# S5 output row stores: the last channel tile's DRAM scratch write moves from the Scalar queue to the SP queue

A Trainium2 kernel in raw Bass, reviewed for correctness before it was run.

## The reference

~~~python
import math
import jax
import jax.numpy as jnp
from jax import lax
import numpy as np
D_MODEL = 1024
BATCH = 1
SEQ = 2048
DEPTH = 1
DEC_BATCH = 8
DEC_SEQ = 4
PAST_LEN = 16384
PAGE_SIZE = 128
S5_WIDTH = D_MODEL // 2
S5_GROUP = 16
S5_GROUPS = S5_WIDTH // S5_GROUP
S5_STATE = 64
GLA_HEADS = 4
GLA_KEY_WIDTH = D_MODEL // 4
GLA_VAL_WIDTH = D_MODEL // 2
GLA_DK = GLA_KEY_WIDTH // GLA_HEADS
GLA_DV = GLA_VAL_WIDTH // GLA_HEADS
GLA_GATE_RANK = 16
GLA_TAU = 16.0
GLA_CHUNK = 64
D_FF = 4 * D_MODEL
EPS = 1e-6
OFF_U = 0
OFF_Q = OFF_U + S5_WIDTH
OFF_K = OFF_Q + GLA_KEY_WIDTH
OFF_V = OFF_K + GLA_KEY_WIDTH
OFF_R = OFF_V + GLA_VAL_WIDTH
OFF_A = OFF_R + GLA_VAL_WIDTH
OFF_GS = OFF_A + GLA_GATE_RANK
OFF_GG = OFF_GS + D_MODEL
IN_WIDTH = OFF_GG + D_MODEL
kernel_name = "s5_gla_gated_hybrid_step"
def rmsnorm(x, g):
    xf = x.astype(jnp.float32)
    y = xf * lax.rsqrt(jnp.mean(xf * xf, axis=-1, keepdims=True) + EPS) * g.astype(jnp.float32)
    return y.astype(x.dtype)
def _complex_combine(e1, e2):
    a1r, a1i, b1r, b1i = e1
    a2r, a2i, b2r, b2i = e2
    return (a2r * a1r - a2i * a1i,
            a2r * a1i + a2i * a1r,
            a2r * b1r - a2i * b1i + b2r,
            a2r * b1i + a2i * b1r + b2i)
def s5_mixer(u, x0_re, x0_im, lam_re, lam_im, log_dt, b_re, b_im, c_re, c_im, d_skip):
    n, l, _ = u.shape
    ug = u.astype(jnp.float32).reshape(n, l, S5_GROUPS, S5_GROUP)
    dt = jnp.exp(log_dt.astype(jnp.float32))[:, None]
    lr = jnp.minimum(lam_re.astype(jnp.float32), -1e-4)
    li = lam_im.astype(jnp.float32)
    mag = jnp.exp(lr * dt)
    ar = mag * jnp.cos(li * dt)
    ai = mag * jnp.sin(li * dt)
    den = lr * lr + li * li
    fr = ((ar - 1.0) * lr + ai * li) / den
    fi = (ai * lr - (ar - 1.0) * li) / den
    br = b_re.astype(jnp.float32)
    bi = b_im.astype(jnp.float32)
    bb_r = fr[:, :, None] * br - fi[:, :, None] * bi
    bb_i = fr[:, :, None] * bi + fi[:, :, None] * br
    bu_r = jnp.einsum('nlgh,gph->nlgp', ug, bb_r)
    bu_i = jnp.einsum('nlgh,gph->nlgp', ug, bb_i)
    x0r = x0_re.astype(jnp.float32)
    x0i = x0_im.astype(jnp.float32)
    bu_r = bu_r.at[:, 0].add(ar * x0r - ai * x0i)
    bu_i = bu_i.at[:, 0].add(ar * x0i + ai * x0r)
    a_r = jnp.broadcast_to(ar, bu_r.shape)
    a_i = jnp.broadcast_to(ai, bu_i.shape)
    _, _, xs_r, xs_i = lax.associative_scan(_complex_combine, (a_r, a_i, bu_r, bu_i), axis=1)
    y = (jnp.einsum('nlgp,ghp->nlgh', xs_r, c_re.astype(jnp.float32))
         - jnp.einsum('nlgp,ghp->nlgh', xs_i, c_im.astype(jnp.float32))
         + d_skip.astype(jnp.float32) * ug)
    y = y.reshape(n, l, S5_WIDTH).astype(u.dtype)
    return y, xs_r[:, -1].astype(x0_re.dtype), xs_i[:, -1].astype(x0_im.dtype)
def gla_mixer(q, k, v, glog, s0):
    n, l = q.shape[0], q.shape[1]
    c = min(GLA_CHUNK, l)
    nc = -(-l // c)
    pad = nc * c - l
    def prep(a):
        a = jnp.pad(a.astype(jnp.float32), ((0, 0), (0, pad), (0, 0), (0, 0)))
        a = a.reshape(n, nc, c, a.shape[2], a.shape[3])
        return jnp.transpose(a, (1, 0, 3, 2, 4))
    qs, ks, vs, gs = prep(q), prep(k), prep(v), prep(glog)
    mask = jnp.tril(jnp.ones((c, c), dtype=bool))[None, None, :, :, None]
    def step(s, inp):
        qc, kc, vc, gc = inp
        b = jnp.cumsum(gc, axis=2)
        o_inter = jnp.einsum('nhcd,nhde->nhce', qc * jnp.exp(b), s)
        diff = b[:, :, :, None, :] - b[:, :, None, :, :]
        dec = jnp.exp(jnp.where(mask, diff, -jnp.inf))
        att = jnp.einsum('nhid,nhjd,nhijd->nhij', qc, kc, dec)
        o_intra = jnp.einsum('nhij,nhje->nhie', att, vc)
        b_last = b[:, :, -1:, :]
        s_new = (jnp.exp(b_last[:, :, 0, :])[..., None] * s
                 + jnp.einsum('nhcd,nhce->nhde', kc * jnp.exp(b_last - b), vc))
        return s_new, o_inter + o_intra
    s_fin, outs = lax.scan(step, s0.astype(jnp.float32), (qs, ks, vs, gs))
    o = jnp.transpose(outs, (1, 0, 3, 2, 4)).reshape(n, nc * c, GLA_HEADS, GLA_DV)[:, :l]
    return o, s_fin.astype(s0.dtype)
def hybrid_layer(x, s5_re0, s5_im0, gla_s0,
                 g_mix, w_in, lam_re, lam_im, log_dt, b_re, b_im, c_re, c_im, d_skip,
                 w_s5_glu, w_gate_up, b_gate, g_gla_norm, w_s5_br, w_gla_br, w_out,
                 g_ffn, w_ff1, w_ff2, g_final):
    n, l, _ = x.shape
    h = rmsnorm(x, g_mix)
    z = h @ w_in
    u = z[..., OFF_U:OFF_Q]
    q = z[..., OFF_Q:OFF_K].reshape(n, l, GLA_HEADS, GLA_DK) * (GLA_DK ** -0.5)
    k = z[..., OFF_K:OFF_V].reshape(n, l, GLA_HEADS, GLA_DK)
    v = z[..., OFF_V:OFF_R].reshape(n, l, GLA_HEADS, GLA_DV)
    r = z[..., OFF_R:OFF_A]
    a_low = z[..., OFF_A:OFF_GS]
    gate_s5 = z[..., OFF_GS:OFF_GG]
    gate_gla = z[..., OFF_GG:IN_WIDTH]
    y5, s5_re, s5_im = s5_mixer(u, s5_re0, s5_im0, lam_re, lam_im, log_dt,
                                b_re, b_im, c_re, c_im, d_skip)
    z5 = jax.nn.gelu(y5)
    o5 = z5 * jax.nn.sigmoid(z5 @ w_s5_glu)
    glog = (jax.nn.log_sigmoid((a_low @ w_gate_up + b_gate).astype(jnp.float32)) / GLA_TAU)
    glog = glog.reshape(n, l, GLA_HEADS, GLA_DK)
    og, gla_s = gla_mixer(q, k, v, glog, gla_s0)
    og = og * lax.rsqrt(jnp.mean(og * og, axis=-1, keepdims=True) + EPS) * g_gla_norm.astype(jnp.float32)
    og = og.reshape(n, l, GLA_VAL_WIDTH).astype(x.dtype) * jax.nn.silu(r)
    merged = jax.nn.sigmoid(gate_s5) * (o5 @ w_s5_br) + jax.nn.sigmoid(gate_gla) * (og @ w_gla_br)
    x = x + merged @ w_out
    h2 = rmsnorm(x, g_ffn)
    x = x + jnp.square(jax.nn.relu(h2 @ w_ff1)) @ w_ff2
    return rmsnorm(x, g_final), s5_re, s5_im, gla_s
def setup_inputs(seed: int = 0) -> dict:
    key = jax.random.key(seed)
    ks = jax.random.split(key, 32)
    f32 = jnp.float32
    nrm = lambda i, shape, scale: jax.random.normal(ks[i], shape, f32) * scale
    n_idx = jnp.arange(S5_STATE, dtype=f32)[None, :]
    return {
        "x_prompt": nrm(0, (BATCH, SEQ, D_MODEL), 1.0),
        "x_sample": nrm(1, (DEC_BATCH, DEC_SEQ, D_MODEL), 1.0),
        "state_s5_re": nrm(2, (DEC_BATCH, S5_GROUPS, S5_STATE), 1.0),
        "state_s5_im": nrm(3, (DEC_BATCH, S5_GROUPS, S5_STATE), 1.0),
        "state_gla": nrm(4, (DEC_BATCH, GLA_HEADS, GLA_DK, GLA_DV), 0.5),
        "g_mix": 1.0 + nrm(5, (D_MODEL,), 0.02),
        "w_in": nrm(6, (D_MODEL, IN_WIDTH), D_MODEL ** -0.5),
        "lam_re": -0.5 + nrm(7, (S5_GROUPS, S5_STATE), 0.01),
        "lam_im": jnp.pi * n_idx + nrm(8, (S5_GROUPS, S5_STATE), 0.01),
        "log_dt": jax.random.uniform(ks[9], (S5_GROUPS,), f32, math.log(1e-3), math.log(1e-1)),
        "b_re": nrm(10, (S5_GROUPS, S5_STATE, S5_GROUP), (2.0 * S5_GROUP) ** -0.5),
        "b_im": nrm(11, (S5_GROUPS, S5_STATE, S5_GROUP), (2.0 * S5_GROUP) ** -0.5),
        "c_re": nrm(12, (S5_GROUPS, S5_GROUP, S5_STATE), (2.0 * S5_STATE) ** -0.5),
        "c_im": nrm(13, (S5_GROUPS, S5_GROUP, S5_STATE), (2.0 * S5_STATE) ** -0.5),
        "d_skip": nrm(14, (S5_GROUPS, S5_GROUP), 1.0),
        "w_s5_glu": nrm(15, (S5_WIDTH, S5_WIDTH), S5_WIDTH ** -0.5),
        "w_gate_up": nrm(16, (GLA_GATE_RANK, GLA_KEY_WIDTH), GLA_GATE_RANK ** -0.5),
        "b_gate": nrm(17, (GLA_KEY_WIDTH,), 0.01),
        "g_gla_norm": 1.0 + nrm(18, (GLA_DV,), 0.02),
        "w_s5_br": nrm(19, (S5_WIDTH, D_MODEL), S5_WIDTH ** -0.5),
        "w_gla_br": nrm(20, (GLA_VAL_WIDTH, D_MODEL), GLA_VAL_WIDTH ** -0.5),
        "w_out": nrm(21, (D_MODEL, D_MODEL), D_MODEL ** -0.5),
        "g_ffn": 1.0 + nrm(22, (D_MODEL,), 0.02),
        "w_ff1": nrm(23, (D_MODEL, D_FF), D_MODEL ** -0.5),
        "w_ff2": nrm(24, (D_FF, D_MODEL), D_FF ** -0.5),
        "g_final": 1.0 + nrm(25, (D_MODEL,), 0.02),
    }
def reference(x_prompt, x_sample, state_s5_re, state_s5_im, state_gla,
              g_mix, w_in, lam_re, lam_im, log_dt, b_re, b_im, c_re, c_im, d_skip,
              w_s5_glu, w_gate_up, b_gate, g_gla_norm, w_s5_br, w_gla_br, w_out,
              g_ffn, w_ff1, w_ff2, g_final):
    weights = (g_mix, w_in, lam_re, lam_im, log_dt, b_re, b_im, c_re, c_im, d_skip,
               w_s5_glu, w_gate_up, b_gate, g_gla_norm, w_s5_br, w_gla_br, w_out,
               g_ffn, w_ff1, w_ff2, g_final)
    p_re0 = jnp.zeros((x_prompt.shape[0], S5_GROUPS, S5_STATE), state_s5_re.dtype)
    p_im0 = jnp.zeros((x_prompt.shape[0], S5_GROUPS, S5_STATE), state_s5_im.dtype)
    p_gla0 = jnp.zeros((x_prompt.shape[0], GLA_HEADS, GLA_DK, GLA_DV), state_gla.dtype)
    y_prompt = x_prompt
    y_sample = x_sample
    for _ in range(DEPTH):
        y_prompt, p_re, p_im, p_gla = hybrid_layer(y_prompt, p_re0, p_im0, p_gla0, *weights)
        y_sample, s_re, s_im, s_gla = hybrid_layer(y_sample, state_s5_re, state_s5_im, state_gla, *weights)
    return (y_prompt, y_sample, p_re, p_im, p_gla, s_re, s_im, s_gla)
_drawn_inputs = setup_inputs
def setup_inputs(seed=0):
    import zlib
    import numpy as np
    out = dict(_drawn_inputs(seed))
    spreads = {}
    factors = {'lam_re': 4.161, 'b_gate': 8.0, 'g_gla_norm': 8.0, 'g_ffn': 3.249, 'g_final': 2.777}
    for name, (base, spread) in spreads.items():
        noise = np.random.default_rng([zlib.crc32(name.encode()), seed]).standard_normal(out[name].shape)
        drawn = base * np.exp(spread * noise) if base else spread * noise
        out[name] = jnp.asarray(drawn.astype(out[name].dtype))
    for name, factor in factors.items():
        out[name] = (out[name] * factor).astype(out[name].dtype)
    return out
~~~

## The kernel before

This version passed the check below.

Parts that the change does not touch are left out, as marked.

~~~python
from contextlib import ExitStack
import concourse.bass as bass
import numpy as np
from concourse import mybir
F32 = mybir.dt.float32
F32R = mybir.dt.float32r
U8 = mybir.dt.uint8
ALU = mybir.AluOpType
ACT = mybir.ActivationFunctionType
P = 128
D_MODEL = 1024
SEQ = 2048
DEC_BATCH, DEC_SEQ = 8, 4
S5_WIDTH, S5_GROUP, S5_GROUPS, S5_STATE = 512, 16, 32, 64
HEADS, DK, DV = 4, 64, 128
RANK = 16
TAU = 16.0
D_FF = 4096
EPS = 1e-6
HALVES = 2
TP = SEQ // HALVES
DS = DEC_BATCH // HALVES
DT = DS * DEC_SEQ
N = TP + DT
QS = DEC_BATCH
QT = QS * DEC_SEQ
NT = [TP, TP + QT]
W = NT[1]
BLK = [[(0, 512), (512, 512)], [(0, 352), (352, 352), (704, 352)]]
NB = [len(blocks) for blocks in BLK]
WIDE = [blocks[0][1] for blocks in BLK]
KT_D = D_MODEL // P
KT_S = S5_WIDTH // P
WB = 4 * P
RING = 4
RAW = 2
J = 8
PAIRS = S5_GROUPS // 2
NC = TP // J
UC = [NC, NC + 2 * QS]
YC = [NC, NC + QS]
EC = NC + 2
C_T, C_PR, C_PI, C_QR, C_QI, C_EC, C_ES = 0, 256, 384, 512, 640, 768, 768 + EC
C_W = 768 + 2 * EC
X_PIECE = 2
CR = 4
C = 128
CHUNKS = TP // C
STEPS = [CHUNKS, CHUNKS + 1]
LEVELS = [64, 32, 16, 8, 4, 2, 1]
NL = len(LEVELS)
DEC_LEVELS = [l for l, s in enumerate(LEVELS) if 2 * s <= DEC_SEQ]
DEC_W = QS // 2 * 2 * DV
DE_K, DE_Q = NL * 2 * C, (NL + 1) * 2 * C
DE_W = (NL + 2) * 2 * C
IT_A = 0
IT_GLU = IT_A + 6
IT_M1 = IT_GLU + 1
IT_R = IT_M1 + 6
IT_M2 = IT_R + 2
IT_OUT = IT_M2 + 6
IT_FF = IT_OUT + 4
ITERS = IT_FF + 32
FF_GROUPS = D_FF // (4 * P)
D_JOBS = ([("bg", m) for m in range(4)] + [("glu", m) for m in range(4)] + [("bg", 4), ("bg", 5)]
          + [("bs", 0), ("bg", 6), ("bs", 1), ("bg", 7)] + [("bs", m) for m in range(2, 8)])
JOBS = ([("k", m) for m in range(2)] + [("u", m) for m in range(4)] + [("v", m) for m in range(4)]
        + [("gs", m) for m in range(8)] + [("r", m) for m in range(4)] + [("gg", m) for m in range(8)] + D_JOBS)
JOB = {job: j for j, job in enumerate(JOBS)}
GATES_BACK = {2: ("gg", 2), 3: ("gs", 0), 4: ("gg", 4), 5: ("gs", 2), 6: ("gg", 6), 7: ("gs", 4), 8: ("gs", 6)}
BANK_USES = [n * len(JOBS) // 2 for n in NB]
BANK_BASE = [0, BANK_USES[0]]
DENSE_BASE = [0, (NB[0] - 1) * len(JOBS)]
JOB_AT = {"k": (IT_A * RING + 12, 2, 2), "u": (IT_A * RING, 2, 2), "v": (IT_A * RING + 16, 2, 2),
# ... lines 75 to 79 left out
LOADS = [IT_A * RING + 8 + x for x in range(4)]
JOB_FIRST = []
# ... lines 82 to 87 left out
HALF_BLOCKS = ITERS * RING
B_JOBS = [("gs", m) for m in range(1, 8)] + [("r", m) for m in range(4)]
B_EACH = [[(3, 1, 1), (3, 1, 2)] * (CHUNKS // 2), [(4, 2, 2)] * CHUNKS + [(2, 0, 0)]]
C_JOBS = [("gg", m) for m in range(1, 8)]
C_EACH = [[4, 2, 1, 2, 2, 2, 1, 2, 2, 1, 2, 1, 3, 2, 1, 0], [5, 2, 2, 3, 2, 3, 2, 3, 2, 3, 2, 2, 4, 4, 3, 0]]
# ... lines 93 to 104 left out
PARTS = [2 * HEADS, 2 * HEADS + 1]
PARTS_BASE = [0, PARTS[0]]
OG_HIGH = [11, 11, 12, 12]
RT = 8 * W
A_H, A_H1, A_O, A_Z, A_M = 0, RT, 2 * RT, 3 * RT, 4 * RT
A_G = 5 * RT
A_E, E_W = A_G + 2 * W, 1096
A_END = A_E + E_W
REGIONS = [("h0", A_H, RT), ("h1", A_H1, RT), ("o", A_O, RT), ("z", A_Z, RT), ("m", A_M, RT),
           ("g", A_G, 2 * W), ("e", A_E, E_W)]
X_HI = [A_H, A_Z]
X_LO = [A_H1, A_O]
QKV = [A_Z, A_H1]
WORK = [A_M, A_H]
SIDE = [A_O, A_M]
S_WA, S_WH, S_WL = 0, 1024, 2048
S_LOW, S_GT = 3072, [3072 + W, 0]
S_UP = [5184, 5184 + J * UC[1]]
S_STAGE = [6336, 6336 + W]
S_R3 = 5280
S_DE = [0, DE_W]
S_ATT = 2 * DE_W
S_S0, S_KTM, S_QM = DE_W, [S_STAGE[1], 0], S_ATT + HEADS * QT
S_Y, S_YM = 0, [W, J * YC[1]]
S_T, S_W = [4352 + 130 * q for q in range(4)], [4352 + 520 + 130 * q for q in range(2)]
S_TMP = 4352
S_SMALL = 7488
W_R = S5_GROUPS * UC[1]
Q_V = 4 * W
C_SLOT = [C_W * r for r in range(CR)]
E_VTS = A_E
E_ST = [A_E + HEADS * DV + 2 * YC[1] * x for x in range(2)]
E_JUNK, E_MS = E_ST[0], E_ST[1] + 2 * YC[1]
E_NORM = A_E
E_TH, E_TT, E_SIN, E_SINH, E_COS = (A_E + 144 * x for x in range(5))
E_PRR, E_PIR = A_E + 720, A_E + 848
B_C, B_BB, B_TMP, B_CBD, B_K, B_SKIP = (A_Z + Q_V + x for x in (0, 1024, 1536, 2560, 3584, 2048))
P_STAGE = [A_O, A_Z + Q_V]
T_STAGE = A_M + 4096
E_SHIFT = A_M + 8192
ANGLES = 9
SETS = {"q": (1, 1), "gate": (1, 1), "out": (4, 4), "ff": (48, 48)}
SET_BASE, SET_TOTAL = {}, [0, 0]
for _name in SETS:
    SET_BASE[_name] = tuple(SET_TOTAL)
    SET_TOTAL = [a + b for a, b in zip(SET_TOTAL, SETS[_name])]
NORM = [{"x": 0, "ffn": 1, "y": 3}, {"x": 2, "ffn": 4, "y": 5}]
NORM_HALF = [0, 0, 1, 0, 1, 1]
SUM_BASE = [sum(NB[h] for h in NORM_HALF[:n]) for n in range(len(NORM_HALF) + 1)]
NORM_USED = [{"ffn": 0, "y": 6}, {"ffn": 12}]
SP_X, SP_OG, SP_Z5, SP_O5, SP_MG, SP_H2, SP_ALL = 0, 8, 12, 16, 20, 28, 36
V_MIX, V_FFN, V_FIN, V_BG, V_GLA, V_SEQ = 0, 8, 16, 24, 26, 27
V_ALL = V_SEQ + DS
MAGIC = 12582912.0
# ... lines 159 to 169 left out
class Arena:
# ... lines 171 to 177 left out
    def __getitem__(self, key):
        rows, span = key
        tensor, start = self.find(span.start)
        return tensor[rows, span.start - start:span.stop - start]
    def at(self, col, offset, n):
        tensor, start = self.find(col)
        return tensor[:, bass.ds(col - start + offset, n)]
def build(nc, xT, wpack, wa, wgu_d, vec_d, ident_d, masks_d, dmask_d, s5small, b_d, c_d, cbd_d, dcol_d,
          s5dec_d, gladec_d, yT, s5_prompt, gla_prompt, s5_dec_out, gla_dec_out):
    u_dram = [nc.dram_tensor(f"u_scratch{h}", (KT_S, P, J, UC[h]), F32, kind="Internal").ap() for h in range(HALVES)]
    y_dram = [nc.dram_tensor(f"y_scratch{h}", (KT_S, P, J, YC[h]), F32, kind="Internal").ap() for h in range(HALVES)]
    c_dram = nc.dram_tensor("s5_constants", (PAIRS, P, C_W), F32, kind="Internal").ap()
    gs_dram = nc.dram_tensor("gate_s5_scratch", (KT_D, P, W), F32, kind="Internal").ap()
    gg_dram = nc.dram_tensor("gate_gla_scratch", (KT_D, P, W), F32, kind="Internal").ap()
    with ExitStack() as ctx:
# ... lines 193 to 197 left out
        def sb(name, shape, dt=F32):
            return ctx.enter_context(nc.sbuf_tensor(name, shape, dt))
        def sem(name):
            return ctx.enter_context(nc.semaphore(name))
# ... lines 202 to 224 left out
        ps = ctx.enter_context(nc.psum_tensor("ps", [P, 8, 512], F32))
# ... lines 226 to 249 left out
        k_done, k_ready, shift_done = sem("k_done"), sem("k_ready"), sem("shift_done")
        c_landed = [sem(f"c_landed{s}") for s in range(CR)]
        chunk_in_done, chunk_in_read = sem("chunk_in_done"), sem("chunk_in_read")
        state_ready, yrow_done, yrow_read = sem("state_ready"), sem("yrow_done"), sem("yrow_read")
        yrow_stored, gelu_ready = sem("yrow_stored"), sem("gelu_ready")
        yperm_landed = [sem(f"yperm_landed{m}") for m in range(KT_S)]
        s5dec_landed, s5dec_ready, s5dec_stored = sem("s5dec_landed"), sem("s5dec_ready"), sem("s5dec_stored")
        diff_ready, exp_ready, mul_ready = sem("diff_ready"), sem("exp_ready"), sem("mul_ready")
# ... lines 258 to 285 left out
            return half * SET_TOTAL[s] + SET_BASE[stage][s] + n
        def block_bank(half, job, b):
            return 6 + (NB[half] * JOB[job] + b) % 2
        def block_made(half, job, b):
            return DENSE_BASE[half] + (NB[half] - 1) * JOB[job] + b + 1
        def block_read(half, job, b):
            n = NB[half] * JOB[job] + b
            return dense_read[n % 2], BANK_BASE[half] + n // 2 + 1
        def job_used(half, job):
            last = JOB_FIRST[JOB[job] + 1] - 1
            return w_used[last % RING], half * ITERS + last // RING + 1
        def full_count(half, n):
            return half * (SP_ALL - KT_S - HEADS - KT_D) + n - (KT_S + HEADS if n > SP_Z5 else 0)
        def small(name, n=1):
            k = SMALL.index(name)
            return sml[:, k:k + n, :] if n > 1 else sml[:, k, :]
        def rows_of(h):
            return slice(64 * (h % 2), 64 * (h % 2) + 64), h // 2
        def r_tile(half, m):
            return ft(half, WORK[half] + W_R, m) if m < 3 else ft(half, SIDE[half] + S_R3)
        def r_tile_lo(half, m):
            return rt(half, WORK[half] + W_R, m) if m < 3 else rt(half, SIDE[half] + S_R3)
        def qk_chunk(half, first, c, L):
            at = QKV[half] + first * W
            return fa[:, at:at + 2 * W].rearrange("p (t n) -> p t n", t=2)[:, :, c * C:c * C + L]
        def v_chunk(half, c):
            return E_VTS if c == CHUNKS else QKV[half] + Q_V + c * HEADS * DV
        def two(at, L):
            return fv(at, 2 * L).rearrange("p (t n) -> p t n", t=2)
        def levels(dec):
            return DEC_LEVELS if dec else range(NL)
        def sum_bank(n, b):
            return 3 + b if n == NORM[0]["y"] else 6 + b % 2
        consts = [(vec[:, :], vec_d), (ident[:, :], ident_d), (wgu[:, :], wgu_d), (dcol[:, :], dcol_d)]
        mask_floats = [(fv(A_M, NL * 256 + 512), masks_d)]
        block = ctx.enter_context(nc.Block())
        @block.sync
        def _(sp):
            def gla_gate_back(half, m):
                sp.wait_ge(gg_stored[m % 2], (half * 4 + m // 2 + 1) * 16)
                sp.dma_start(ft(half, X_LO[half], m), gg_dram[m, :, 0:NT[half]]).then_inc(gg_landed[m], 16)
            def s5_gate_back(half, m):
                sp.wait_ge(gs_stored[m % 2], (half * 4 + m // 2 + 1) * 16)
                sp.dma_start(ft(half, X_HI[half], m), gs_dram[m, :, 0:NT[half]]).then_inc(gs_landed[m], 16)
            def branch_loads(half, n):
                if n == 0:
                    sp.wait_ge(*job_used(half, ("gg", KT_D - 1)))
                    gla_gate_back(half, 0)
                    gla_gate_back(half, 1)
                elif n == 1:
                    sp.wait_ge(yrow_stored, (half + 1) * KT_S * 16 * J)
                    m, yc = KT_S - 1, YC[half]
                    sp.dma_start(fv(SIDE[half] + S_Y + m * S_YM[half], J * yc), y_dram[half][m].rearrange("p j c -> p (j c)")
                                 ).then_inc(yperm_landed[m], 16)
                elif n in GATES_BACK:
                    kind, m = GATES_BACK[n]
                    for x in (m, m + 1):
                        if kind == "gg":
                            gla_gate_back(half, x)
                        else:
                            s5_gate_back(half, x)
            for half in range(HALVES):
                for i in range(IT_FF * RING):
                    branch_loads(half, i - JOB_FIRST[JOB["bg", 0]] - RING)
                    g = half * HALF_BLOCKS + i
                    if g >= RAW:
                        sp.wait_ge(w_split[(g - RAW) % RING], (g - RAW) // RING + 1)
                    sp.dma_start(w_raw[:, g % RAW, :], wpack[LOADS[i]]).then_inc(w_landed[g % RAW], 16)
                with sp.Fori(IT_FF, ITERS) as it:
                    for s in range(RING):
                        sp.wait_ge(w_split[(s - RAW) % RING], half * ITERS + it + (1 if s >= RAW else 0))
                        sp.dma_start(w_raw[:, s % RAW, :], wpack[bass.ds(it * RING + s, 1)].rearrange(
                            "o p n -> p (o n)")).then_inc(w_landed[s % RAW], 16)
        @block.gpsimd
        def _(pool):
            pool.memset(zero[:, :], 0.0)
            pool.drain()
            def split(s, n):
                raw = w_raw[:, s % RAW, :]
                pool.wait_ge(w_landed[s % RAW], (n * (RING // RAW) + s // RAW + 1) * 16)
                if not isinstance(n, int):
                    pool.wait_ge(w_used[s], n)
                pool.tensor_tensor(w_hi[:, s, :], raw, zero[:, :].to_broadcast([P, WB]), ALU.subtract)
                pool.drain()
                pool.tensor_tensor(w_lo[:, s, :], raw, w_hi[:, s, :].bitcast(F32), ALU.subtract
                                   ).then_inc(w_split[s], 1)
            for s in range(RING):
                split(s, 0)
            with pool.Fori(1, HALVES * ITERS) as n:
                for s in range(RING):
                    split(s, n)
        @block.tensor
        def _(pe):
            def set_free(half, s, stage, n):
                pe.wait_ge(set_read[s], set_count(half, s, stage, n))
            def three(out, wh, wl, h, l, first, last):
                pe.matmul(out, wh, h, start=first, stop=False)
                pe.matmul(out, wh, l, start=False, stop=False)
                return pe.matmul(out, wl, h, start=False, stop=last)
            def tiles_of(half, s, k, total, wh, wl, hi, lo):
                for b, (c0, cn) in enumerate(BLK[half]):
                    ins = three(ps[:, 3 * s + b, 0:cn], wh, wl, hi(k)[:, c0:c0 + cn], lo(k)[:, c0:c0 + cn],
# ... lines 388 to 449 left out
            G_RE, G_IM = WORK[0], WORK[0] + 2048
            def s5_kernel():
# ... lines 452 to 454 left out
                for t in range(PAIRS):
                    out = ps[:, 0, 2 * S5_GROUP * t:2 * S5_GROUP * (t + 1)]
                    pe.matmul(out, fv(G_RE + P * t, P), fv(B_CBD + 2 * S5_GROUP * t, 2 * S5_GROUP), start=True, stop=False)
                    last = pe.matmul(out, fv(G_IM + P * t, P), fv(B_CBD + 512 + 2 * S5_GROUP * t, 2 * S5_GROUP),
                                     start=False, stop=True)
                last.then_inc(k_done, 1)
# ... lines 461 to 468 left out
            def s5_shifts(js):
                pe.wait_ge(k_ready, 1)
                for j in js:
                    if j >= 4:
                        pe.wait_ge(t_ready, j - 3)
                    w0 = S5_GROUP * (J - 1 - j)
                    pe.matmul(ps[:, j % 4, 0:512], fv(E_SHIFT + w0, P), fv(B_K, 512), start=True, stop=True
                              ).then_inc(shift_done, 1)
# ... lines 477 to 490 left out
            def gla_keys(half, c):
                L = QT if c == CHUNKS else C
# ... lines 493 to 501 left out
            def gla_levels(half, c):
# ... lines 503 to 505 left out
                for l in levels(dec):
                    for h in range(HEADS):
                        rows, t = rows_of(h)
                        col, at = l * 128 + t * (L // 2), de + l * 256 + t * L
                        right = fa[rows, at:at + L].rearrange("p (b two s) -> p b two s", two=2, s=LEVELS[l])[:, :, 1, :]
                        last = pe.matmul(ps[0:L, 2 * (col // 512) + h % 2, col % 512:col % 512 + L // 2],
                                         fa[rows, at:at + L], right, start=True, stop=True)
                    if l == 3:
                        last.then_inc(level_a_done, 1)
                q, k = qk_chunk(half, 0, c, L), qk_chunk(half, 2, c, L)
                pe.wait_ge(kht_ready, n + 1)
                for h in range(HEADS):
                    rows, t = rows_of(h)
                    last = pe.matmul(ps[0:L, 4 + h % 2, t * L:t * L + L], k[rows, t, :], q[rows, t, :],
                                     start=True, stop=True)
                last.then_inc(level_done, 1)
            def gla_sums(half, c):
# ... lines 523 to 526 left out
                for h in range(HEADS):
                    rows, t = rows_of(h)
                    kk = h * DK
                    last = pe.matmul(ps[rows, 5, 256 + t * DV:256 + (t + 1) * DV], khT[:, kk:kk + DK],
                                     fv(vt + h * DV, DV), start=True, stop=True)
                last.then_inc(sup_done, 1)
            def gla_dec_sums(half):
                pe.wait_ge(ktm_ready, 1)
                for s in range(QS):
                    for h in range(HEADS):
                        rows, t = rows_of(h)
                        kk, at = SIDE[half] + S_KTM[s // 4] + s % 4 * 256 + h * DK, (s * 2 + t) * DV
                        last = pe.matmul(ps[rows, at // 512, at % 512:at % 512 + DV], fa[0:QT, kk:kk + DK],
                                         fa[0:QT, E_VTS + h * DV:E_VTS + (h + 1) * DV], start=True, stop=True)
                last.then_inc(sup_done, 1)
            def gla_outs(half, c):
# ... lines 543 to 555 left out
                for t in range(2):
                    for s in range(QS if dec else 1):
                        for h in (2 * t, 2 * t + 1):
                            rows, _ = rows_of(h)
                            if dec:
                                qm, s0 = SIDE[half] + S_QM + (t * QS + s) * QT, SIDE[half] + S_S0 + (s * 2 + t) * DV
                                pe.matmul(out(h), fa[rows, qm:qm + QT], fa[rows, s0:s0 + DV], start=(s == 0), stop=False)
                            else:
                                qq = de + DE_Q + t * L
                                pe.matmul(out(h), fa[rows, qq:qq + L], gla_s[rows, c % 2, t, :], start=True, stop=False)
                    for h in (2 * t, 2 * t + 1):
                        slot = SIDE[half] + S_ATT + (2 * (h % 2) + t) * L
# ... lines 568 to 570 left out
            def s5_in(half, t):
                r, uc = t % CR, UC[half]
                pe.wait_ge(c_landed[r], (half * (PAIRS // CR) + t // CR + 1) * 16)
                pe.wait_ge(chunk_in_read, half * PAIRS + t)
                for g in range(2):
# ... lines 576 to 580 left out
            def s5_rows(half, t):
                pe.wait_ge(state_ready, half * PAIRS + t + 1)
                pe.wait_ge(yrow_read, half * PAIRS + max(t - 1, 0))
                at, st, uc, yc = QKV[half] + C_SLOT[t % CR], E_ST[t % 2], UC[half], YC[half]
                def out(g):
                    return ps[:, 2 * (t % 2) + g, 0:yc]
                def rows(g):
                    return slice(64 * g, 64 * g + 64)
                for g in range(2):
                    pe.matmul(out(g), fv(at + C_T + P * g, P), fv(WORK[half] + (t * 2 + g) * uc, yc), start=True, stop=False)
                for g in range(2):
                    pe.matmul(out(g), fa[rows(g), at + C_QR:at + C_QR + P], fa[rows(g), st:st + yc], start=False, stop=False)
                for g in range(2):
                    last = pe.matmul(out(g), fa[rows(g), at + C_QI:at + C_QI + P], fa[rows(g), st + yc:st + 2 * yc],
                                     start=False, stop=True)
                last.then_inc(yrow_done, 1)
# ... lines 597 to 644 left out
            for half in range(HALVES):
# ... lines 646 to 657 left out
                gate_products(half)
                for m in range(1, KT_S):
                    dense_tile(half, ("u", m), x_hi, x_lo)
                dense_tile(half, ("v", 0), x_hi, x_lo)
# ... lines 662 to 719 left out
                for kind, m in D_JOBS:
                    if kind == "bg":
                        dense_tile(half, ("bg", m), og_hi, og_lo)
                    else:
                        if m == 0:
                            pe.wait_ge(split_ready, half * SP_ALL + (SP_Z5 if kind == "glu" else SP_O5) + KT_S)
                        dense_tile(half, (kind, m), z_hi, z_lo)
                pe.wait_ge(yrow_read, (half + 1) * PAIRS)
                pe.wait_ge(ocols_read, PARTS_BASE[half] + PARTS[half])
                m_hi, m_lo = (lambda k: rt(half, WORK[half], k)), (lambda k: rt(half, X_LO[half], k))
# ... lines 730 to 752 left out
        def _(act):
# ... lines 754 to 895 left out
            def values_out(half, m):
# ... lines 897 to 899 left out
                at, bank = QKV[half] + Q_V, 3 * (m % 2)
                rows = fv(at, CHUNKS * HEADS * DV).rearrange("p (a c n) -> p a c n", a=2, c=4)[:, :, :, m * DV:(m + 1) * DV]
                for a in range(2):
                    last = act.activation(rows[:, a], ps[:, bank + a, :].rearrange("p (c n) -> p c n", c=4), ACT.Copy)
                if half:
                    last = act.activation(fa[0:QT, E_VTS + m * DV:E_VTS + (m + 1) * DV], ps[0:QT, bank + 2, 0:DV],
# ... lines 906 to 941 left out
            def u_by_chunks(half, j):
# ... lines 943 to 949 left out
                act.dma_start(fv(WORK[half], S5_GROUPS * uc)[j * 16:(j + 1) * 16, :].rearrange("p (g c) -> p g c", c=uc),
                              u_dram[half].rearrange("m (g h) j c -> j h (m g) c", h=S5_GROUP)[j]).then_inc(u_landed, 16)
            def keys_out(half, c):
                L, n = QT if c == CHUNKS else C, half * CHUNKS + c
# ... lines 954 to 970 left out
            def load_consts(half, t):
                act.dma_start(fv(QKV[half] + C_SLOT[t % CR], C_W), c_dram[t]).then_inc(c_landed[t % CR], 16)
            def first_consts(half):
                act.wait_ge(level_done, half * CHUNKS + STEPS[half])
                act.wait_ge(mul_ready, half * CHUNKS + STEPS[half])
                for t in range(CR):
                    load_consts(half, t)
            def gla(half):
# ... lines 979 to 997 left out
            def gla_gate_out(half, m, b):
# ... lines 999 to 1003 left out
                        act.wait_ge(gg_stored[m % 2], (half * 4 + m // 2) * 16)
                evac_block(half, job, b, ft(half, stage), ACT.Sigmoid)
                if b == NB[half] - 1:
                    tile_read(half, job)
                    act.dma_start(gg_dram[m, :, 0:NT[half]], ft(half, stage)).then_inc(gg_stored[m % 2], 16)
            def y_store(half, m):
                act.wait_ge(yrow_read, half * PAIRS + (m + 1) * CR)
                yc = YC[half]
                rows = fv(SIDE[half] + S_Y + m * S_YM[half], J * yc)
                for j in range(J):
                    act.dma_start(y_dram[half][m].rearrange("(g h) j c -> j h g c", h=S5_GROUP)[j],
                                  rows[j * 16:(j + 1) * 16, :].rearrange("p (g c) -> p g c", c=yc)).then_inc(yrow_stored, 16)
            def y_load(half, m):
                act.wait_ge(yrow_stored, (half * KT_S + m + 1) * 16 * J)
                yc = YC[half]
                act.dma_start(fv(SIDE[half] + S_Y + m * S_YM[half], J * yc), y_dram[half][m].rearrange("p j c -> p (j c)")
                              ).then_inc(yperm_landed[m], 16)
            def s5(half):
                squares = [fa[:, E_MS:E_MS + HEADS * CHUNKS]]
                if half:
                    squares.append(fa[0:QT, E_MS + HEADS * CHUNKS:E_MS + HEADS * STEPS[half]])
                act.drain()
                for ms in squares:
                    act.activation(ms, ms, ACT.Ln, bias=eps[0:ms.shape[0], :], scale=1.0 / DV)
                act.drain()
                for ms in squares:
                    last = act.activation(ms, ms, ACT.Exp, scale=-0.5)
                last.then_inc(oroot_ready, 1)
                for b in range(NB[half]):
                    gla_gate_out(half, 0, b)
                act.drain()
                for m in range(HEADS):
                    last = act.activation(r_tile(half, m), r_tile(half, m), ACT.Silu)
                last.then_inc(silu_ready, 1)
                if half:
                    act.wait_ge(s0_ready, 1)
                    for x in range(HALVES):
                        act.dma_start(gla_dec_out[1 - x], fv(SIDE[half] + S_S0 + x * DEC_W, DEC_W)).then_inc(s0_stored, 16)
                yc = YC[half]
                for t in range(PAIRS):
                    act.wait_ge(yrow_done, half * PAIRS + t + 1)
                    if half and t == CR:
                        act.wait_ge(s0_stored, 32)
                    act.activation(fv(SIDE[half] + S_Y + t // CR * S_YM[half] + t % CR * 2 * yc, 2 * yc).rearrange("p (g c) -> p g c", g=2),
                                   ps[:, 2 * (t % 2):2 * (t % 2) + 2, 0:yc], ACT.Copy).then_inc(yrow_read, 1)
                    if t + CR < PAIRS:
                        load_consts(half, t + CR)
                    if t % CR == CR - 1:
                        if t >= CR:
                            y_load(half, t // CR - 1)
                        y_store(half, t // CR)
                    for job, b, x in c_parts(half, t):
                        if x:
                            gla_gate_out(half, job[1], b)
                    for h in range(HEADS):
                        if t == OG_HIGH[h]:
                            act.wait_ge(ocols_read, PARTS_BASE[half] + PARTS[half])
                            act.activation(rt(half, QKV[half] + Q_V, h), r_tile(half, h), ACT.Copy).then_inc(hi_ready, 1)
                if half:
                    act.wait_ge(s5dec_ready, 1)
                    for x in range(HALVES):
                        act.dma_start(s5_dec_out[1 - x], s5_new[:, x, :, :, :]).then_inc(s5dec_stored, 16)
            def branches(half):
                for m in range(KT_S):
                    act.wait_ge(yperm_landed[m], (half + 1) * 16)
                    z = ft(half, WORK[half], m)
                    yc = YC[half]
                    yp = fv(SIDE[half] + S_Y + m * S_YM[half], J * yc).rearrange("p (j c) -> p j c", j=J)
                    last = act.activation(z[:, 0:TP].rearrange("p (c j) -> p c j", j=J),
                                          yp[:, :, 0:NC].rearrange("p j c -> p c j"), ACT.Gelu_apprx_tanh)
                    if half:
                        last = act.activation(z[:, TP:W].rearrange("p (q j) -> p q j", j=DEC_SEQ),
                                              yp[:, 0:DEC_SEQ, NC:yc].rearrange("p j c -> p c j"), ACT.Gelu_apprx_tanh)
                    last.then_inc(gelu_ready, 1)
                    act.wait_ge(gelu_ready, half * KT_S + m + 1)
                    act.activation(rt(half, QKV[half], m), ft(half, WORK[half], m), ACT.Copy).then_inc(hi_ready, 1)
                def gate(m):
                    act.wait_ge(gs_landed[m], (half + 1) * 16)
                    act.activation(ft(half, X_HI[half], m), ft(half, X_HI[half], m), ACT.Sigmoid).then_inc(gs_ready, 1)
                for m in range(KT_S):
                    if m >= 2:
                        act.wait_ge(full_ready, full_count(half, SP_O5 + m - 1))
                    evac_tile(half, ("glu", m), ft(half, A_G, m % 2), ACT.Sigmoid)
                    gate(m)
                act.wait_ge(*job_used(half, ("glu", KT_S - 1)))
                high_parts(half, SP_O5, KT_S, WORK[half], QKV[half])
                for m in range(KT_S, KT_D):
                    gate(m)
                for m in range(KT_D):
                    act.wait_ge(full_ready, full_count(half, SP_MG + m + 1))
                    act.activation(rt(half, WORK[half], m), ft(half, X_LO[half], m), ACT.Copy).then_inc(hi_ready, 1)
                    residual_load(half, m)
            def out_and_ff(half):
                for k in range(KT_D):
                    act.wait_ge(set_read[k % 2], set_count(half, k % 2, "out", k // 2 + 1))
                    act.activation(rt(half, QKV[half], k), ft(half, X_HI[half], k), ACT.Copy, scale=vec[:, V_FFN + k:V_FFN + k + 1]
                                   ).then_inc(hi_ready, 1)
                    if k >= 2:
                        act.wait_ge(sq_used, NORM_USED[half]["ffn"] + k - 1)
                    act.activation(ft(half, A_G, min(k, 1)), ft(half, X_HI[half], k), ACT.Square).then_inc(sq_ready, 1)
                norm_root(NORM[half]["ffn"], E_NORM)
# ... lines 1105 to 1215 left out
        def _(dve):
# ... lines 1217 to 1335 left out
            def s5_tables():
                def g3(at):
                    return fv(at, 256).rearrange("p (t h) -> p t h", t=PAIRS)
                def over_h(a):
                    return a.unsqueeze(2).to_broadcast([P, PAIRS, S5_GROUP])
                b_re, b_im, c_re, c_im = (g3(B_C + 256 * q) for q in range(4))
                bb_re, bb_im = g3(B_BB), g3(B_BB + 256)
# ... lines 1343 to 1348 left out
                tmp = fv(A_M + 4096, 2048).rearrange("p (t j h) -> p t j h", t=PAIRS, j=J)
                wide = [P, PAIRS, J, S5_GROUP]
                p_re, p_im = (x.rearrange("p j t -> p t j").unsqueeze(3).to_broadcast(wide) for x in powers(1, J))
                cw_re, cw_im = (x.unsqueeze(2).to_broadcast(wide) for x in (c_re, c_im))
# ... lines 1353 to 1381 left out
                for half_t in range(2):
                    t0, n = 8 * half_t, 8
                    part = [P, n, J, S5_GROUP]
                    g_re, g_im = (fv(A_M + 2048 * q + 1024 * half_t, 1024).rearrange("p (t s h) -> p t s h", t=n, s=J)
                                  for q in range(2))
# ... lines 1387 to 1402 left out
            def s5_kernels():
                def by_group(at):
                    return fv(at, 512).rearrange("p (g h) -> p g h", h=S5_GROUP)
                tt(by_group(B_SKIP), ident[:, P - S5_GROUP:P].unsqueeze(1).to_broadcast([P, S5_GROUPS, S5_GROUP]),
                   dcol[:, :].unsqueeze(2).to_broadcast([P, S5_GROUPS, S5_GROUP]), ALU.mult)
                dve.drain()
                dve.wait_ge(e_stored, 16)
# ... lines 1410 to 1414 left out
                for j in range(J):
                    dve.wait_ge(shift_done, j + 1)
                    out = fv(T_STAGE, PAIRS * 256).rearrange("p (g j h) -> p g j h", g=S5_GROUPS, j=J)[:, :, j, :]
                    dve.tensor_copy(out, ps[:, j % 4, 0:512].rearrange("p (g h) -> p g h", h=S5_GROUP)
                                    ).then_inc(t_ready, 1)
            def gate_sums(half):
# ... lines 1421 to 1470 left out
            def weights(half, dec, some, diagonal):
                L = QT if dec else C
# ... lines 1473 to 1534 left out
            def s5_pair(half, t):
                T, W = [SIDE[half] + x for x in S_T], [SIDE[half] + x for x in S_W]
                at, st = QKV[half] + C_SLOT[t % CR], E_ST[t % 2]
                def ec(a, n):
                    return fv(at + C_EC + a, n)
                def es(a, n):
                    return fv(at + C_ES + a, n)
                dve.wait_ge(chunk_in_done, half * PAIRS + t + 1)
                uc, yc = UC[half], YC[half]
                xr, xi = ps[:, 4, 0:NC], ps[:, 4, uc:uc + NC]
                tt(fv(T[0], NC), ec(1, NC), xr, ALU.mult)
# ... lines 1546 to 1569 left out
                for q, op in ((0, ALU.subtract), (1, ALU.add)):
                    tt(s5_carry[:, q, t:t + 1], fv(T[2 * q] + NC, 1), fv(T[2 * q + 1] + NC, 1), op)
                    if half:
                        dve.tensor_copy(fv(st + q * yc + NC, QS).rearrange("p (x n) -> p x n", x=HALVES),
                                        s5_dec[:, :, q, t, :])
                    last = tt(fv(st + q * yc, NC), fv(T[2 * q], NC), fv(T[2 * q + 1], NC), op)
                last.then_inc(state_ready, 1)
                dve.drain()
# ... lines 1578 to 1635 left out
            def branches(half):
# ... lines 1637 to 1673 left out
                gla_branch(3)
                for m in range(KT_S):
                    dve.wait_ge(*block_read(half, ("glu", m), NB[half] - 2))
                    dve.wait_ge(*block_read(half, ("glu", m), NB[half] - 1))
# ... lines 1678 to 1680 left out
                for x in range(2 * NB[half]):
                    gla_block(4 + x // NB[half], x % NB[half])
                    if x < KT_S:
                        o5_low(x)
                before = None
# ... lines 1686 to 1724 left out
            for half in range(HALVES):
                if half == 0:
# ... lines 1727 to 1734 left out
                    for x, l in enumerate(DEC_LEVELS + [NL]):
                        L = C if l == NL else C // 2
# ... lines 1737 to 1821 left out
SMALL = (["lam_re", "lam_im", "logdt", "dt", "lr", "lrdt", "mag", "ar", "ai", "t0", "t1", "t2", "t3", "fr", "fi"]
         + ["pr"] + ["pr_"] * J + ["pi"] + ["pi_"] * J)
def lay_out(a):
# ... lines 1825 to 1862 left out
    def level_masks(L, levels):
        j, out = np.arange(L)[:, None], []
        for s in levels:
            i = np.arange(L // 2)[None, :]
            m = (j // (2 * s) == i // s) & (j % (2 * s) < s)
            out.append(np.tile(m, (1, 4)))
        out.append(np.tile(np.eye(L, dtype=bool), (1, 4)))
# ... lines 1870 to 1876 left out
    c = np.stack([by_pair(a["c_re"].transpose(0, 2, 1)), by_pair(a["c_im"].transpose(0, 2, 1))], axis=1)
    cbd = np.zeros((2, S5_STATE, 2, PAIRS, 2, S5_GROUP), f)
    cc = c.reshape(2, S5_STATE, 2, PAIRS, S5_GROUP)
    for g in range(2):
        cbd[g, :, :, :, g, :] = cc[g]
    dcol = np.tile(a["d_skip"].T, (J, 1))
# ... lines 1883 to 1895 left out
OUTS = {"yT": (HALVES, P, KT_D * N), "s5_prompt": (P, 2, PAIRS), "gla_prompt": (P, 2, DV),
        "s5_dec_out": (HALVES, P, 2, PAIRS, DS), "gla_dec_out": (HALVES, P, DS * 2 * DV)}
def kernel(**inputs):
# ... lines 1899 to 1902 left out
    aps = {n: nc.dram_tensor(n, v.shape, mybir.dt.from_np(v.dtype), kind="ExternalInput").ap()
           for n, v in arrays.items()}
    for n, shape in OUTS.items():
        aps[n] = nc.dram_tensor(n, shape, F32, kind="ExternalOutput").ap()
# ... lines 1907 to 1910 left out
    y_sample = np.ascontiguousarray(y[:, TP:N].reshape(DEC_BATCH, DEC_SEQ, D_MODEL))
    sp = got["s5_prompt"].reshape(2, S5_STATE, 2, PAIRS).transpose(2, 3, 0, 1).reshape(2, 1, S5_GROUPS, S5_STATE)
    gp = got["gla_prompt"].reshape(2, DK, 2, DV).transpose(2, 0, 1, 3).reshape(1, HEADS, DK, DV)
    sd = got["s5_dec_out"].reshape(HALVES, 2, S5_STATE, 2, PAIRS, DS).transpose(3, 0, 5, 4, 1, 2)
    sd = sd.reshape(2, DEC_BATCH, S5_GROUPS, S5_STATE)
    gd = got["gla_dec_out"].reshape(HALVES, 2, DK, DS, 2, DV).transpose(0, 3, 4, 1, 2, 5)
    gd = gd.reshape(DEC_BATCH, HEADS, DK, DV)
    return tuple(np.ascontiguousarray(v) for v in (y_prompt, y_sample, sp[0], sp[1], gp, sd[0], sd[1], gd))
~~~

## The change

The S5 rows go through `y_dram` to be regrouped, tile by tile. The change takes the store of the last tile (`m = KT_S - 1`) off the Scalar engine and issues it from SP, which already loads that tile back. SP waits on `yrow_read` for all sixteen pairs, issues the eight stores, waits for the full `yrow_stored` count and loads the tile. ACT is thereby spared eight DMA issues and a wait at the end of the S5 loop, just before the branch phase.

~~~diff
--- before.py
+++ after.py
@@ -332,10 +332,15 @@
                     sp.wait_ge(*job_used(half, ("gg", KT_D - 1)))
                     gla_gate_back(half, 0)
                     gla_gate_back(half, 1)
                 elif n == 1:
+                    m, yc = KT_S - 1, YC[half]
+                    sp.wait_ge(yrow_read, (half + 1) * PAIRS)
+                    rows = fv(SIDE[half] + S_Y + m * S_YM[half], J * yc)
+                    for j in range(J):
+                        sp.dma_start(y_dram[half][m].rearrange("(g h) j c -> j h g c", h=S5_GROUP)[j],
+                                     rows[j * 16:(j + 1) * 16, :].rearrange("p (g c) -> p g c", c=yc)).then_inc(yrow_stored, 16)
                     sp.wait_ge(yrow_stored, (half + 1) * KT_S * 16 * J)
-                    m, yc = KT_S - 1, YC[half]
                     sp.dma_start(fv(SIDE[half] + S_Y + m * S_YM[half], J * yc), y_dram[half][m].rearrange("p j c -> p (j c)")
                                  ).then_inc(yperm_landed[m], 16)
                 elif n in GATES_BACK:
                     kind, m = GATES_BACK[n]
@@ -1050,9 +1055,10 @@
                         load_consts(half, t + CR)
                     if t % CR == CR - 1:
                         if t >= CR:
                             y_load(half, t // CR - 1)
-                        y_store(half, t // CR)
+                        if t // CR < KT_S - 1:
+                            y_store(half, t // CR)
                     for job, b, x in c_parts(half, t):
                         if x:
                             gla_gate_out(half, job[1], b)
                     for h in range(HEADS):
~~~

## The check

The check is the build for the chip, then a run in the instruction-level simulator with its race detector on. The run must end, and the outputs must be finite and agree with the reference within bounds. The ways it can end:

A. it passes
B. a data race: two accesses to the same memory (SBUF, PSUM or DRAM) that nothing orders, a PSUM bank conflict among them
C. a semaphore race: a wait that different increments can meet, or an increment or clear that is not ordered with a wait and can change what the wait sees
D. deadlock or hang: instructions wait on each other for ever, whether the build finds the cycle, the simulator stops, or the run times out
E. NaN or inf turns up in an output or on the way
F. wrong values: finite, but they differ from the reference by more than the check allows
G. a read of memory that was never written or still holds another tile's data, or an access out of bounds
H. the build refuses the kernel: no space, an operand or instruction that the hardware rules do not allow, or a check of the builder such as low-precision accumulation
I. the chip stops the program with an error

## The review, before the run

**Deadlock.** SP now blocks at `n == 1` on `sp.wait_ge(yrow_read, (half + 1) * PAIRS)`. The old code blocked at the same place on the full `yrow_stored` count, and that count could be reached only after ACT had seen this same `yrow_read` value. SP therefore holds back weights no earlier than before. The sixteen `yrow_read` increments come from ACT at t = 0..15. No ACT instruction up to that point depends on SP's stores of the same half. Safe.

**Total counts.** Each half makes 4 tiles × J = 8 stores × 16 = 512 increments. ACT now supplies 384 and SP 128. SP's final wait, `(half + 1) * KT_S * 16 * J`, is 512 then 1024, which needs every store. The load back over the same SBUF rows and the read of `y_dram[half][3]` are therefore ordered after the store.

**SBUF rows of tile 3.** ACT writes them at t = 12..15. The `yrow_read` wait orders SP's reads after all four. ACT next touches the region after `yperm_landed[3]`, which follows SP's full wait. Safe.

**Shapes.** `rows`, the partition slice `j * 16:(j + 1) * 16` and the DRAM view are the expressions of `y_store`, with the same `S_YM[half]` and `YC[half]`. SP can issue this plain float32 copy. No numerics change.

**Skipped store on ACT.** `t // CR < KT_S - 1` keeps tiles 0, 1 and 2, issued at t = 3, 7 and 11. `y_load` is still called for tiles 0, 1 and 2 at t = 7, 11 and 15.

**Intermediate waits on `yrow_stored`.** This place deserves the least trust. `y_load(half, m)` waits for `(half * KT_S + m + 1) * 16 * J`. That was an exact statement while ACT alone issued the stores. At each `y_load(half, m)`, stores m+1 and later had not been issued, because `y_store(half, t // CR)` came after it in ACT's program.

Take t = 15 in half 0. ACT runs the copy that brings `yrow_read` to 16, then enters `y_load(0, 2)`, which waits for 3 × 128 = 384. SP waits for `yrow_read` ≥ 16, which that same copy satisfies. It then issues eight stores that also increment `yrow_stored`. Nothing makes SP wait until ACT has passed its 384 wait.

The other SP waits ahead of this point do not help:
- `job_used(half, ("gg", KT_D - 1))` is met by PE's gate blocks. Both `C_EACH` lists end in 0 at t = 15, so those blocks belong to earlier steps.
- `gg_stored` for tiles 0 and 1 concerns earlier gate stores.
- `w_split` at this depth reaches back through `w_used` only to gate blocks.

The count of 384 can thus be met by 256 from tiles 0 and 1, 120 from tile 2 and 8 from SP's tile 3. Tile 2's last bytes need not have landed when ACT then loads `y_dram[0][2]` over the rows being stored. The Trainium skill, "DMA: Bandwidth & Descriptors", warns of exactly this sharing: a later DMA's early engine completions can fill the count for an earlier one. Half 1 repeats it at 896 = 7 × 128.

In simulated time tile 2's stores, issued after t = 11, have probably landed by t = 15. Values would then be right and only the ordering faulty. Even so, SP's increments are unordered with ACT's wait, which a race detector that checks semaphores should report. The data race on `y_dram[half][2]` and its SBUF rows follows from the same weak wait.

The waits for tiles 0 and 1 stay sound, since SP cannot increment before t = 15. The half-1 waits cannot be met by half-0 stores, because ACT passes `yperm_landed[3]` of half 0 first. A separate semaphore for SP's eight stores would close the gap.

Chances: A 10%, B 10%, C 74%, D 2%, E 0.5%, F 1.5%, G 0.5%, H 1%, I 0.5%.

Forecast: C

## The result

The version failed with a semaphore race.

~~~text
SemaphoreRace: SP (I-208) increments semaphore 171:yrow_stored from 384 to 400 and is not ordered after Activation (I-13876)'s wait for it >= 384, which can be met by Activation (I-13835) (incremented it to 272), Activation (I-13836) (incremented it to 288), Activation (I-13837) (incremented it to 304), Activation (I-13838) (incremented it to 320), Activation (I-13839) (incremented it to 336), Activation (I-13840) (incremented it to 352), Activation (I-13841) (incremented it to 368), Activation (I-13842) (incremented it to 384) and also by Activation (I-13836) (incremented it to 288), Activation (I-13837) (incremented it to 304), Activation (I-13838) (incremented it to 320), Activation (I-13839) (incremented it to 336), Activation (I-13840) (incremented it to 352), Activation (I-13841) (incremented it to 368), Activation (I-13842) (incremented it to 384) and this update: on hardware the wait may pass after either.
~~~

## The repair

A later version passed the same check. Against the failing version:

~~~diff
--- before.py
+++ after.py
@@ -245,19 +245,19 @@
         dt_ready, trig_in, trig_out = sem("dt_ready"), sem("trig_in"), sem("trig_out")
         q_ready, q_stored, e_ready, e_stored, g_ready = (sem("q_ready"), sem("q_stored"), sem("e_ready"),
                                                          sem("e_stored"), sem("g_ready"))
         tp_done, p_ready, t_ready, tp_stored = sem("tp_done"), sem("p_ready"), sem("t_ready"), sem("tp_stored")
         t_stored = sem("t_stored")
         k_done, k_ready, shift_done = sem("k_done"), sem("k_ready"), sem("shift_done")
         c_landed = [sem(f"c_landed{s}") for s in range(CR)]
         chunk_in_done, chunk_in_read = sem("chunk_in_done"), sem("chunk_in_read")
         state_ready, yrow_done, yrow_read = sem("state_ready"), sem("yrow_done"), sem("yrow_read")
-        yrow_stored, gelu_ready = sem("yrow_stored"), sem("gelu_ready")
+        yrow_stored, yrow3_stored, gelu_ready = sem("yrow_stored"), sem("yrow3_stored"), sem("gelu_ready")
         yperm_landed = [sem(f"yperm_landed{m}") for m in range(KT_S)]
         s5dec_landed, s5dec_ready, s5dec_stored = sem("s5dec_landed"), sem("s5dec_ready"), sem("s5dec_stored")
         diff_ready, exp_ready, mul_ready = sem("diff_ready"), sem("exp_ready"), sem("mul_ready")
         vt_done, vt_ready, kht_done, kht_ready = sem("vt_done"), sem("vt_ready"), sem("kht_done"), sem("kht_ready")
         level_a_done, level_done, att_ready = sem("level_a_done"), sem("level_done"), sem("att_ready")
         o_done, o_read, sup_done, s_ready = sem("o_done"), sem("o_read"), sem("sup_done"), sem("s_ready")
         s0_landed, ktm_ready, s0_ready, s0_stored = sem("s0_landed"), sem("ktm_ready"), sem("s0_ready"), sem("s0_stored")
         silu_ready, oroot_ready, onorm_ready = sem("silu_ready"), sem("oroot_ready"), sem("onorm_ready")
         ocols_done, ocols_read, qm_ready = sem("ocols_done"), sem("ocols_read"), sem("qm_ready")
@@ -332,20 +332,20 @@
                     sp.wait_ge(*job_used(half, ("gg", KT_D - 1)))
                     gla_gate_back(half, 0)
                     gla_gate_back(half, 1)
                 elif n == 1:
                     m, yc = KT_S - 1, YC[half]
                     sp.wait_ge(yrow_read, (half + 1) * PAIRS)
                     rows = fv(SIDE[half] + S_Y + m * S_YM[half], J * yc)
                     for j in range(J):
                         sp.dma_start(y_dram[half][m].rearrange("(g h) j c -> j h g c", h=S5_GROUP)[j],
-                                     rows[j * 16:(j + 1) * 16, :].rearrange("p (g c) -> p g c", c=yc)).then_inc(yrow_stored, 16)
-                    sp.wait_ge(yrow_stored, (half + 1) * KT_S * 16 * J)
+                                     rows[j * 16:(j + 1) * 16, :].rearrange("p (g c) -> p g c", c=yc)).then_inc(yrow3_stored, 16)
+                    sp.wait_ge(yrow3_stored, (half + 1) * 16 * J)
                     sp.dma_start(fv(SIDE[half] + S_Y + m * S_YM[half], J * yc), y_dram[half][m].rearrange("p j c -> p (j c)")
                                  ).then_inc(yperm_landed[m], 16)
                 elif n in GATES_BACK:
                     kind, m = GATES_BACK[n]
                     for x in (m, m + 1):
                         if kind == "gg":
                             gla_gate_back(half, x)
                         else:
                             s5_gate_back(half, x)
@@ -1013,19 +1013,19 @@
                     act.dma_start(gg_dram[m, :, 0:NT[half]], ft(half, stage)).then_inc(gg_stored[m % 2], 16)
             def y_store(half, m):
                 act.wait_ge(yrow_read, half * PAIRS + (m + 1) * CR)
                 yc = YC[half]
                 rows = fv(SIDE[half] + S_Y + m * S_YM[half], J * yc)
                 for j in range(J):
                     act.dma_start(y_dram[half][m].rearrange("(g h) j c -> j h g c", h=S5_GROUP)[j],
                                   rows[j * 16:(j + 1) * 16, :].rearrange("p (g c) -> p g c", c=yc)).then_inc(yrow_stored, 16)
             def y_load(half, m):
-                act.wait_ge(yrow_stored, (half * KT_S + m + 1) * 16 * J)
+                act.wait_ge(yrow_stored, (half * (KT_S - 1) + m + 1) * 16 * J)
                 yc = YC[half]
                 act.dma_start(fv(SIDE[half] + S_Y + m * S_YM[half], J * yc), y_dram[half][m].rearrange("p j c -> p (j c)")
                               ).then_inc(yperm_landed[m], 16)
             def s5(half):
                 squares = [fa[:, E_MS:E_MS + HEADS * CHUNKS]]
                 if half:
                     squares.append(fa[0:QT, E_MS + HEADS * CHUNKS:E_MS + HEADS * STEPS[half]])
                 act.drain()
                 for ms in squares:
~~~

## Which parts matter

Each of these was run through the same check:

- only the part of the repair at lines 254 to 254 (from `yrow_stored, gelu_ready = sem("yrow_stored"), sem("gelu_ready")`) of the failing version: failed with a semaphore race, as before
- only the part of the repair at lines 1022 to 1022 (from `act.wait_ge(yrow_stored, (half * KT_S + m + 1) * 16 * J)`) of the failing version: failed with a semaphore race, as before
- the repair without its part at lines 341 to 342 (from `rows[j * 16:(j + 1) * 16, :].rearrange("p (g c) -> p g c", c=yc)).then`) of the failing version: failed with a semaphore race, as before
- the repair without its part at lines 1022 to 1022 (from `act.wait_ge(yrow_stored, (half * KT_S + m + 1) * 16 * J)`) of the failing version: deadlocked ("DeadlockException: Deadlock detected! / simulate(): machine quiescent with 49 timeline(s) still parked — deadlock: /   core 0 I-14605: parked on SemWait { wait: SyncWait { sync_type: semaphore, id: 171, ant_name: Some("yrow_stored"), wait_mode: sem_ge_imm, wait_value: Some(640), wait_reg: None }, receive_overhead_ns: 4 }")

## Why

**The fault.** `yrow_stored` had one issuer, ACT. The change adds SP as a second, while ACT still waits on intermediate counts in `y_load`:

`act.wait_ge(yrow_stored, (half * KT_S + m + 1) * 16 * J)`

With J = 8, one tile's stores add 128. While ACT alone stored, each such wait was exact: at t = 7, 11 and 15 `y_load(half, t // CR - 1)` stands before the next `y_store` in ACT's code. No later tile's increment could be in flight.

**How the message arises.** Only one wait in `y_load` has the value 384: half 0, m = 2, reached at t = 15. Just before it, ACT's copy for t = 15 brings `yrow_read` to 16. That is what SP waits for in `sp.wait_ge(yrow_read, (half + 1) * PAIRS)`. SP may then issue its eight stores, each with `then_inc(yrow_stored, 16)`, and nothing makes it stay behind ACT's wait for 384.

The eight ACT updates listed, from 272 to 384, are tile 2's stores, since tiles 0 and 1 account for 256. The second set leaves out the update to 272 and adds SP's. So seven stores of tile 2 and one of tile 3 also make 384. ACT could then load `y_dram[0][2]`, and overwrite the SBUF rows being stored, with one store of tile 2 unfinished.

**The repair.** Lines 341 to 342 give SP's stores their own semaphore, `yrow3_stored`, and make SP wait on that for 128 and then 256. `yrow_stored` again has ACT as its only issuer, so with the counts of line 1022 its waits are exact again. This cures the ordering; it does not merely quiet the checker. The run that left lines 341 to 342 out still raced.

SP no longer waits for tiles 0 to 2, and needs no such wait: it loads only tile 3, whose rows and DRAM block are separate.

Line 254 only declares the semaphore. Alone it changed nothing, but lines 341 to 342 need the name.

Line 1022 does not remove the race; alone it raced as before, and for half 0 the new formula gives the same 384. It keeps the counts consistent, because `yrow_stored` now gains 384 per half instead of 512. Without it the run deadlocked at 640, which is `y_load(1, 0)` at t = 7. By then ACT has issued 384 in half 0 and 128 in half 1, in all 512. The wait for 640 comes first in ACT's code; `y_store(1, 1)`, which would supply the missing 128, comes after it in the same trip. ACT waits for its own later instruction.

**Not settled.** The report names half 0 only. The same arithmetic at 896 in half 1 follows from the code, but no report shows it. Whether the values would have been wrong in the simulator is not shown. Lines 341 and 342 were not tried apart.

## On a chip

It can do harm on a chip: the Trainium skill, in "DMA: Bandwidth & Descriptors", says that when DMAs in flight share a semaphore, early completions of a later one can fill the count for an earlier one, and reports stale data seen from this. Here ACT could load tile 2 from `y_dram` before its last store has landed. How often is not shown, and the code issues tile 2's stores four pairs ahead of the wait, so the window may be narrow.

## The review in hindsight

The review forecast C and was right. The deciding step was to leave the changed lines and recheck every other wait on the shared semaphore: "That was an exact statement while ACT alone issued the stores." It then set t = 15 against SP's condition, noted that "Nothing makes SP wait until ACT has passed its 384 wait", and named the very wait in the report. It also kept apart values that would probably be right from an order that nothing guarantees, which is why it put C well above F.

Its proposed cure was incomplete. "A separate semaphore for SP's eight stores would close the gap" leaves out the other side of the count: with SP's 128 gone from `yrow_stored`, ACT's half-1 thresholds of 640, 768 and 896 must come down to 512, 640 and 768. The run of the repair without line 1022 deadlocked at 640. Adding up ACT's remaining increments, 3 × 128 per half, against `half * KT_S` would have shown this before any run.

## What to carry to other kernels

When a DMA moves to another issuing engine and keeps its semaphore, recheck every wait on that semaphore, the partial counts above all: a total wait can stay right while an intermediate one becomes ambiguous. Ask for each wait whether any other increment may arrive before it is passed. When the increments are split onto a second semaphore, recompute every threshold that carries a running total across trips, or an old total can become unreachable.
